# A change to a kernel

A Trainium2 kernel in Tile. Each change is traced through the code before it is run; then its result is given, and at the end why.

## The inputs

From the reference program:

~~~python
D_MODEL = 1024
BATCH = 1
SEQ = 256
DEPTH = 2
CTX_LEN = 256
GRID_W = 64
GLA_HEADS = 4
GLA_KEY = D_MODEL // 2
GLA_VAL = D_MODEL
GLA_DK = GLA_KEY // GLA_HEADS
GLA_DV = GLA_VAL // GLA_HEADS
GLA_GATE_RANK = 16
GLA_TAU = 16.0
GLA_CHUNK = 64
MLA_HEADS = D_MODEL // 128
MLA_Q_RANK = 3 * D_MODEL // 8
MLA_KV_RANK = D_MODEL // 4
MLA_NOPE = 128
MLA_ROPE = 64
MLA_V = 128
MLA_SCALE = (MLA_NOPE + MLA_ROPE) ** -0.5
ROPE_F = MLA_ROPE // 4
ROPE_BASE = 10000.0
Q_BLOCK = 128
CONV_CH = D_MODEL
CONV_WIDTH = 31
D_FF = 128 * ((8 * D_MODEL // 3 + 127) // 128)
FFN_CONV_WIDTH = 3
DN_ALPHA = (2.0 * DEPTH) ** 0.25
DN_BETA = (8.0 * DEPTH) ** -0.25
NORM_EPS = 1e-6
IN_SPLITS = (GLA_KEY, GLA_KEY, GLA_VAL, GLA_VAL, GLA_GATE_RANK, GLA_GATE_RANK,
             MLA_Q_RANK, MLA_KV_RANK, MLA_ROPE, 2 * CONV_CH, 3 * D_MODEL)
N_IN = sum(IN_SPLITS)
kernel_name = 'hybrid_gla_mla_conformer_dit_trunk'
~~~

The reference program's inputs, by name, type and shape:

~~~text
x: float32 [1, 256, 1024]
c: float32 [1, 1024]
ctx: float32 [1, 256, 1024]
c_ctx: float32 [1024]
w_ada: float32 [2, 1024, 6144]
b_ada: float32 [2, 6144]
w_in: float32 [2, 1024, 8928]
b_in: float32 [2, 8928]
gla_wa_f: float32 [2, 16, 512]
gla_ba_f: float32 [2, 512]
gla_wa_b: float32 [2, 16, 512]
gla_ba_b: float32 [2, 512]
gla_norm_g: float32 [2, 1024]
gla_wo: float32 [2, 1024, 1024]
mla_q_norm: float32 [2, 384]
mla_kv_norm: float32 [2, 256]
mla_wuq: float32 [2, 384, 1536]
mla_wukv: float32 [2, 256, 2048]
mla_wo: float32 [2, 1024, 1024]
conv_dw: float32 [2, 31, 1024]
conv_db: float32 [2, 1024]
conv_ln_g: float32 [2, 1024]
conv_ln_b: float32 [2, 1024]
conv_wo: float32 [2, 1024, 1024]
w_out: float32 [2, 1024, 1024]
ln1_g: float32 [2, 1024]
ln1_b: float32 [2, 1024]
ffn_wup: float32 [2, 1024, 5632]
ffn_dw: float32 [2, 3, 5632]
ffn_db: float32 [2, 5632]
ffn_wdown: float32 [2, 2816, 1024]
ln2_g: float32 [2, 1024]
ln2_b: float32 [2, 1024]
~~~

## The kernel

This version passes the check below. Parts that the changes do not touch are left out, as marked.

~~~python
from contextlib import ExitStack, contextmanager, nullcontext
import numpy as np
import concourse.bass as bass
import concourse.tile as tile
from concourse import mybir
F32 = mybir.dt.float32
F32R = mybir.dt.float32r
U8 = mybir.dt.uint8
AF = mybir.ActivationFunctionType
ALU = mybir.AluOpType
AX = mybir.AxisListType
P = 128
L = 2
CTX = 256
T = 512
NCOL = 63
NF = 22
ALPHA = (2.0 * L) ** 0.25
EPS = 1e-6
TAU = 16.0
MSCALE = 192.0 ** -0.5
C_FB, C_K, C_Q, C_CQ, C_CKV, C_KR, C_CONV, C_R, C_GATE = 0, 1, 5, 9, 12, 14, 15, 31, 39
_o = 0
VO = {}
for _n, _w in (("b_in", NCOL), ("b_ada", 48), ("gng", 8), ("qn", 3), ("kvn", 2), ("cdw", 248), ("cdb", 8),
               ("clg", 8), ("clb", 8), ("l1g", 8), ("l1b", 8), ("l2g", 8), ("l2b", 8), ("fdw", 132), ("fdb", 44)):
    VO[_n] = _o
    _o += _w
NV = _o
CO = {}
_o = 0
for _n, _w in (("ident", 128), ("ones", 128), ("o1024", 128), ("triF", 128),
               ("triB", 128), ("sF", 128), ("sB", 128), ("perm", 128), ("ropeC", 256), ("ropeS", 256), ("sel", 2),
               ("o16", 2)):
    CO[_n] = _o
    _o += _w
NC_ = _o
def host_consts():
    c = np.zeros((P, NC_), np.float32)
    def put(n, a):
        c[:, CO[n]:CO[n] + a.shape[1]] = a
    i = np.arange(P)
    put("ident", np.eye(P, dtype=np.float32))
    put("ones", np.ones((P, P), np.float32))
    put("o1024", np.full((P, P), 1.0 / 1024, np.float32))
    put("triF", (i[:, None] <= i[None, :]).astype(np.float32) / TAU)
    put("triB", (i[:, None] >= i[None, :]).astype(np.float32) / TAU)
    put("sF", (i[:, None] > i[None, :]).astype(np.float32) / TAU)
    put("sB", (i[:, None] < i[None, :]).astype(np.float32) / TAU)
    pm = np.zeros((P, P), np.float32)
    for o in range(P):
        if (o // 16) % 2 == 0:
            pm[o + 16, o] = -1.0
        else:
            pm[o - 16, o] = 1.0
    put("perm", pm)
    t = np.arange(256)
    inv = np.float32(10000.0) ** (np.float32(-2.0) * np.arange(16, dtype=np.float32) / np.float32(32.0))
    pos = np.stack([t // 64, t % 64]).astype(np.float32)
    ch = np.arange(P) % 64
    ang = pos[ch // 32][:, :] * inv[ch % 16][:, None]
    put("ropeC", np.cos(ang).astype(np.float32))
    put("ropeS", np.sin(ang).astype(np.float32))
    sel = np.zeros((P, 2), np.float32)
    for j in range(4):
        for m in range(2):
            sel[32 * j + m, m] = 1.0
    put("sel", sel)
    put("o16", np.full((P, 2), 1.0 / TAU, np.float32))
    m = np.zeros((P, 7, P), np.float32)
    for li, s in enumerate((64, 32, 16, 8, 4, 2, 1)):
        m[:, li] = (i[:, None] // (2 * s) == i[None, :] // (2 * s)) & (i[:, None] // s != i[None, :] // s)
    return c, m
def host_pack(inp):
    f = {k: np.asarray(v) for k, v in inp.items()}
    out = {}
    x = np.concatenate([f["ctx"][0], f["x"][0]], 0)
    out["xT"] = x.T.reshape(8, P, T)
    cc = np.stack([f["c_ctx"], f["c"][0]], -1)
    out["cT"] = cc.reshape(8, P, 2).transpose(1, 0, 2)
    def cols(w, fill):
        z = lambda n, v=0.0: np.full(w.shape[:-1] + (n,), v, np.float32)
        sl = lambda a, b: w[..., a:b]
        fb = [sl(3072, 3088), z(1, fill), z(15), sl(3088, 3104), z(1, fill), z(15)]
        parts = fb + fb
        parts += [sl(512, 1024), sl(0, 512), sl(3104, 3488), sl(3488, 3744), sl(3744, 3808), sl(3744, 3808)]
        for i in range(8):
            parts += [sl(3808 + i * P, 3808 + (i + 1) * P), sl(4832 + i * P, 4832 + (i + 1) * P)]
        parts += [sl(2048, 3072), sl(5856, 8928)]
        return np.concatenate(parts, -1)
    def blocked(w):
        l, k, n = w.shape
        return w.reshape(l, k // P, P, n // P, P).transpose(0, 3, 2, 1, 4).reshape(l, n // P, P, k)
    def fm(v):
        return v.reshape(L, -1, P).transpose(0, 2, 1)
# ... lines 96 to 99 left out
    up = f["ffn_wup"].reshape(L, 1024, 2, NF, P).transpose(0, 1, 3, 2, 4).reshape(L, 1024, 2 * NF * P)
    out["w_up"] = blocked(up)
    out["w_down"] = blocked(f["ffn_wdown"])
    uq = f["mla_wuq"].reshape(L, 3, P, 4, 2, 192)
    uq = np.concatenate([uq[..., 0, :P], uq[..., 1, :P], uq[..., 0, P:], uq[..., 1, P:]], -1)
    out["w_uq"] = uq.reshape(L, 3, P, 4, 3, P).transpose(0, 3, 2, 4, 1, 5).reshape(L, 4, P, 1152)
    kv = f["mla_wukv"].reshape(L, 2, P, 4, 2, 2, P)
    kn = kv[..., 0, :].transpose(0, 3, 2, 4, 1, 5).reshape(L, 4, P, 512)
    vv = kv[..., 1, :].transpose(0, 3, 2, 1, 4, 5).reshape(L, 4, P, 512)
    out["w_ukv"] = np.concatenate([kn, vv], -1)
    wa = np.zeros((L, P, 512), np.float32)
    for r0 in (0, 64):
        wa[:, r0:r0 + 16] = f["gla_wa_f"]
        wa[:, r0 + 16] = f["gla_ba_f"]
        wa[:, r0 + 32:r0 + 48] = f["gla_wa_b"]
        wa[:, r0 + 48] = f["gla_ba_b"]
    out["wa"] = wa
    out["v_b"] = f["b_in"][:, None, 1024:2048]
    vec = np.zeros((L, P, NV), np.float32)
    def put(n, a):
        vec[:, :, VO[n]:VO[n] + a.shape[2]] = a
    put("b_in", fm(cols(f["b_in"], 1.0)))
    put("b_ada", fm(f["b_ada"]))
    put("gng", fm(f["gla_norm_g"]))
    put("qn", fm(f["mla_q_norm"]))
    put("kvn", fm(f["mla_kv_norm"]))
    put("cdw", f["conv_dw"].reshape(L, 31, 8, P).transpose(0, 3, 2, 1).reshape(L, P, 248))
    put("cdb", fm(f["conv_db"]))
    put("clg", fm(f["conv_ln_g"]))
    put("clb", fm(f["conv_ln_b"]))
    put("l1g", fm(f["ln1_g"]))
    put("l1b", fm(f["ln1_b"]))
    put("l2g", fm(f["ln2_g"]))
    put("l2b", fm(f["ln2_b"]))
    put("fdw", f["ffn_dw"].reshape(L, 3, 2, NF, P).transpose(0, 4, 3, 2, 1).reshape(L, P, 132))
    put("fdb", f["ffn_db"].reshape(L, 2, NF, P).transpose(0, 3, 2, 1).reshape(L, P, 44))
    out["vec"] = vec
    out["cst"], out["lmask"] = host_consts()
    return {k: np.ascontiguousarray(v) for k, v in out.items()}
class Nul:
    shape = (P, T)
    def __getattr__(self, n):
        return self
    def __call__(self, *a, **k):
        return self
    def __getitem__(self, i):
        return self
    def __enter__(self):
        return self
    def __exit__(self, *a):
        return False
class Trunk:
    PFD, PFS = 3, 2
    BOOST = 400
    LATER = 600
    RC = (1.0, 2.4, 1.8)
    def __init__(self, tc, a, out, ctx, plan, dbg=None):
        self.a, self.out = a, out
        self.dbg = dbg or {}
        self.cnt = 0
        self.bg, self.inbg = [], False
        self.plan, self.noted, self.nul = plan, [], Nul()
        if plan is None:
            self.tc = self.nc = self.cp = self.vp = self.wr = self.wh = self.wl = self.sp = self.bp = self.hp = self.nul
            self.stp = self.sm = self.pg = self.pm = self.dp = self.a = self.out = self.nul
            self.dbg = {}
            return
        self.nc, self.tc = tc.nc, tc
        self.wi, self.wnext, self.wraw, self.wready = 0, [0, 0], {}, {}
        pool = lambda name, bufs, **k: ctx.enter_context(tc.tile_pool(name=name, bufs=bufs, **k))
        self.cp = pool("cp", 1)
        self.vp = pool("vp", 2)
        self.wr = pool("wr", 4)
        self.wh = pool("wh", 3)
        self.wl = pool("wl", 3)
        self.sp = pool("sp", 13)
        self.bp = pool("bp", 28)
        self.hp = pool("hp", 2)
        self.stp = pool("stp", 6)
        self.sm = pool("sm", 8)
        self.pg = pool("pg", 2, space=bass.MemoryType.PSUM)
        self.pm = pool("pm", 6, space=bass.MemoryType.PSUM)
        self.dp = pool("dp", 1, space=bass.MemoryType.DRAM)
    def nm(self, s):
        self.cnt += 1
        return f"{s}{self.cnt}"
    def s(self, n="s", dt=F32):
        return self.sp.tile([P, T], dt, tag="s", name=self.nm(n))
    def d(self, n="d", dt=F32):
        return self.bp.tile([P, 2, T], dt, tag="d", name=self.nm(n))
    def psg(self):
        return self.pg.tile([P, T], F32, tag="g", name=self.nm("pg"))
    def psm(self):
        return self.pm.tile([P, T], F32, tag="m", name=self.nm("pm"))
    def small(self, w):
        return self.sm.tile([P, w], F32, tag=f"sm{w}", name=self.nm("sm"))
    def dump(self, name, ap):
        if name in self.dbg:
            self.nc.sync.dma_start(self.dbg[name], ap)
    def vec(self, n, i=0, w=1):
        o = VO[n] + i
        return self.v[:, o:o + w]
    def c(self, n):
        w = {"ropeC": 256, "ropeS": 256, "sel": 2, "o16": 2}.get(n, 128)
        return self.cst[:, CO[n]:CO[n] + w]
    def wload(self, *key, raw=False):
        if self.plan is None:
            self.noted.append(key + (raw,))
            return self.nul, self.nul
        i = self.wi
        assert self.plan[i] == key + (raw,)
        self.wi += 1
        while self.wnext[0] <= min(i + self.PFD, len(self.plan) - 1):
            self.wfetch(self.wnext[0])
            self.wnext[0] += 1
        while self.wnext[1] <= min(i + self.PFS, len(self.plan) - 1):
            self.wsplit(self.wnext[1])
            self.wnext[1] += 1
        return self.wready.pop(i)
    def wfetch(self, i):
        *key, c0, n, raw = self.plan[i]
        src = self.a[key[0]]
        for k in key[1:]:
            src = src[k]
        t = self.wr.tile([P, 1024], F32, tag="wr", name=self.nm("wr"))
        self.nc.sync.dma_start(t[:, :n], src[:, c0:c0 + n])
        self.wraw[i] = t
    def first(self):
        return self.tc.high_priority(self.BOOST)
    @contextmanager
    def later(self):
        if self.plan is None:
            yield
            return
        p = self.tc.cur_priority
        self.tc.cur_priority = p + self.LATER
        yield
        self.tc.cur_priority = p + (self.tc.cur_priority - p - self.LATER)
    def wsplit(self, i):
        nc = self.nc
        *key, c0, n, raw = self.plan[i]
        t = self.wraw.pop(i)
        if raw:
            self.wready[i] = t, None
            return
        hi = self.wh.tile([P, 1024], F32R, tag="wh", name=self.nm("wh"))
        lo = self.wl.tile([P, 1024], F32R, tag="wl", name=self.nm("wl"))
        with self.first():
            nc.scalar.copy(hi[:, :n], t[:, :n])
            nc.vector.tensor_tensor(lo[:, :n], t[:, :n], hi[:, :n].bitcast(F32), ALU.subtract)
        self.wready[i] = hi, lo
    def mm3(self, ps, pairs):
        n = len(pairs)
        for i, (wh, wl, xh, xl) in enumerate(pairs):
            self.nc.tensor.matmul(ps, wh, xh, start=(i == 0), stop=False)
            self.nc.tensor.matmul(ps, wh, xl, start=False, stop=False)
            self.nc.tensor.matmul(ps, wl, xh, start=False, stop=(i == n - 1))
    def split(self, src, n, bias=None, names="x"):
        nc = self.nc
        w = self.d(names, F32R)
        hi, lo = w[:, 0, :], w[:, 1, :]
        nc.scalar.copy(hi[:, :n], src)
        nc.vector.tensor_tensor(lo[:, :n], src, hi[:, :n].bitcast(F32), ALU.subtract)
        return hi, lo
    def proj(self, col, c0, n):
        self.tick()
        wh, wl = self.wload("w_in", self.l, col, 0, 1024)
        ps = self.psg()
        self.mm3(ps[:, :n], [(wh[:, k * P:(k + 1) * P], wl[:, k * P:(k + 1) * P],
                              self.xh[k][:, c0:c0 + n], self.xl[k][:, c0:c0 + n]) for k in range(8)])
        return ps[:, :n]
    def square(self, which, m, yh, yl, n):
        self.tick()
        wh, wl = self.wload("w_sq", self.l, which, m, 0, 1024)
        ps = self.psg()
        self.mm3(ps[:, :n], [(wh[:, k * P:(k + 1) * P], wl[:, k * P:(k + 1) * P],
                              yh[k][:, :n], yl[k][:, :n]) for k in range(8)])
        return ps[:, :n]
    def sumsq(self, ps, x, i, last):
        nc = self.nc
        n = x.shape[-1]
        q = self.s("sq")
        nc.scalar.activation(q[:, :n], x, AF.Square)
        nc.tensor.matmul(ps[:, :n], self.c("ones"), q[:, :n], start=(i == 0), stop=last)
    def rstd(self, ps, nf, n):
        nc = self.nc
        nb = n // P
        dg = self.s("dg")
        idb = self.c("ident").unsqueeze(1).to_broadcast([P, nb, P])
        dg3 = dg[:, :n].rearrange("p (b t) -> p b t", t=P)
        nc.vector.tensor_tensor(dg3, ps[:, :n].rearrange("p (b t) -> p b t", t=P), idb, ALU.mult)
        va = self.small(4)
        nc.vector.tensor_reduce(va[:, :nb], dg3, AX.X, ALU.add)
        nc.vector.tensor_scalar(va[:, :nb], va[:, :nb], 1.0 / nf, EPS, ALU.mult, ALU.add)
        rs = self.small(4)
        nc.gpsimd.tensor_tensor(rs[:, :nb], va[:, :nb], self.mhalf[:, :nb], ALU.pow)
        nc.vector.tensor_tensor(dg3, idb, rs[:, :nb].unsqueeze(2).to_broadcast([P, nb, P]), ALU.mult)
        ps2 = self.psm()
        nc.tensor.matmul(ps2[:, :n], self.c("ones"), dg[:, :n], start=True, stop=True)
        return ps2[:, :n]
    def centre(self, r, n):
        nc = self.nc
        acc = self.s("macc")
        nc.vector.tensor_tensor(acc[:, :n], r[0][:, :n], r[1][:, :n], ALU.add)
        for i in range(2, 8):
            nc.vector.tensor_tensor(acc[:, :n], acc[:, :n], r[i][:, :n], ALU.add)
        ps = self.psm()
        nc.tensor.matmul(ps[:, :n], self.c("o1024"), acc[:, :n], start=True, stop=True)
        pv = self.psm()
        for i in range(8):
# ... lines 310 to 312 left out
    def ada_bg(self, l, blocks, mod):
        nc = self.nc
        for b in blocks:
            pa = self.psm()
            for q in range(4):
                raw = self.wload("w_ada", l, b, q, 0, 1024, raw=True)[0]
                for x in range(2):
                    k = 2 * q + x
                    j = k % 4
                    nc.tensor.matmul(pa[32 * j:32 * j + 32, :], self.sc[:, k, :], raw[:, x * T:(x + 1) * T],
                                     start=(k < 4), stop=(k >= 4))
                if q < 3:
                    yield
            self.ada_out(l, b, mod, pa)
            yield
    def ada_out(self, l, b, mod, pa):
        nc = self.nc
        av = self.s("av")
        nc.scalar.copy(av, pa)
        pt = self.psm()
        for i in range(4):
            nc.tensor.transpose(pt[:, i * P:(i + 1) * P], av[:, i * P:(i + 1) * P], self.c("ident"))
        p4 = pt.rearrange("p (i j m) -> p i j m", j=4, m=32)[:, :, :, 0:2].rearrange("p i j m -> p i m j")
        dst = mod[:, b * 4:b * 4 + 4, :]
        nc.vector.tensor_reduce(dst, p4, AX.X, ALU.add)
        ba = self.vecs[l][:, VO["b_ada"] + b * 4:VO["b_ada"] + b * 4 + 4].unsqueeze(2).to_broadcast([P, 4, 2])
        nc.vector.scalar_tensor_tensor(dst, dst, 1.0 if b // 2 in (1, 4) else 0.0, ba, ALU.add, ALU.add)
    def newmod(self):
        return self.vp.tile([P, 48, 2], F32, tag="mod", name=self.nm("mod"))
# ... lines 342 to 355 left out
    def finish(self, gen):
        self.inbg = True
        for _ in gen:
            pass
        self.inbg = False
    def modulate(self, x, i, base, ns):
        nc = self.nc
        xm = self.s("xm")
        n = 256 * ns
        for s in range(ns):
            st = s if ns == 2 else 1
            h = slice(s * 256, s * 256 + 256)
            nc.vector.tensor_scalar(xm[:, h], x[:, h], self.mod[:, (base + 1) * 8 + i, st:st + 1],
                                    self.mod[:, base * 8 + i, st:st + 1], ALU.mult, ALU.add)
        return self.split(xm[:, :n], n, names="xm")
# ... lines 371 to 394 left out
    def lsb(self, d, b):
        h, t = b
        return self.ls[t][:, d, h * P:(h + 1) * P]
# ... lines 398 to 459 left out
    def state(self, old, el, kd, v):
        nc = self.nc
        ps = self.psm()
        nc.tensor.matmul(ps[:, :256], kd, v, start=True, stop=True)
        st = self.stp.tile([P, 256], F32, tag="st", name=self.nm("st"))
        if old is None:
            nc.scalar.copy(st, ps[:, :256])
        else:
            nc.vector.scalar_tensor_tensor(st, old, el, ps[:, :256], ALU.mult, ALU.add)
        return st
    def values(self, h):
        nc = self.nc
        w = [self.wload("w_v", self.l, h, c * 1024, 1024) for c in range(2)]
        v = self.d("v")
        for half in range(2):
            ps = self.psg()
            for t in range(2):
                tt = half * 2 + t
                self.mm3(ps[:, t * 256:(t + 1) * 256],
                         [(self.xh[k][:, tt * P:(tt + 1) * P], self.xl[k][:, tt * P:(tt + 1) * P],
                           w[k // 4][0][:, (k % 4) * 256:(k % 4 + 1) * 256],
                           w[k // 4][1][:, (k % 4) * 256:(k % 4 + 1) * 256]) for k in range(8)])
            with self.first():
                nc.vector.tensor_tensor(
                    v[:, half, :].rearrange("p (t e) -> p t e", t=2), ps.rearrange("p (t e) -> p t e", t=2),
                    self.vb[:, h // 2, (h % 2) * 256:(h % 2 + 1) * 256].unsqueeze(1).to_broadcast([P, 2, 256]), ALU.add)
        return [v[:, t // 2, (t % 2) * 256:(t % 2 + 1) * 256] for t in range(4)]
    def qscaled(self, out, ps, h):
        self.nc.vector.tensor_scalar(out, ps, self.vec("b_in", C_Q + h), 128.0 ** -0.5, ALU.add, ALU.mult)
    def gla_proj(self, heads):
# ... lines 490 to 508 left out
        for h in heads:
            ys[h] = self.d("y")
            for e in range(2):
                ps = self.proj(C_R + 2 * h + e, T - n, n)
                with self.first():
                    nc.scalar.activation(ys[h][:, e, :n], ps, AF.Silu, bias=self.vec("b_in", C_R + 2 * h + e))
        return kq, kc, vs, ys
    def gla_unit(self, heads, kq, kc, vs, ys):
        nc = self.nc
        l1 = self.last
        if l1:
            blocks = [(h, t) for h in heads for t in (2, 3)]
            cblocks = [(h, t) for h in heads for t in (0, 1)]
        else:
            blocks = [(heads[0], t) for t in range(4)]
        S = {}
        att, qe, ec = self.inside(kq, blocks)
        kd = self.kdecay(kq[:, 0, :], blocks)
        col = {b: i for i, b in enumerate(blocks)}
        kdb = lambda d, b: kd[:, d, col[b] * P:(col[b] + 1) * P]
        elb = lambda d, b: ec[:, d, col[b] * P + (P - 1) * (1 - d):col[b] * P + (P - 1) * (1 - d) + 1]
        if l1:
            ckd = self.kdecay(kc, cblocks)
            pe = self.psm()
            for d in range(2):
                for i, b in enumerate(cblocks):
                    nc.tensor.matmul(pe[:, 4 * d + i:4 * d + i + 1], self.lsb(d, b), self.c("o16")[:, :1],
                                     start=True, stop=True)
            ce = self.small(8)
            nc.scalar.activation(ce, pe[:, :8], AF.Exp)
            ccol = {b: i for i, b in enumerate(cblocks)}
        for h in heads:
            for d, order in ((0, (0, 1, 2)), (1, (1, 0, 3))):
                st = None
                nxt = {0: (1, 2, 3), 1: (0, 3, 2)}[d]
                for t, to in zip(order, nxt):
                    b = (h, t)
                    if l1 and t < 2:
                        st = self.state(st, ce[:, 4 * d + ccol[b]:4 * d + ccol[b] + 1],
                                        ckd[:, d, ccol[b] * P:(ccol[b] + 1) * P], vs[h][t])
                    else:
                        st = self.state(st, elb(d, b), kdb(d, b), vs[h][t])
                    S[d, h, to] = st
        pos = []
        for e in range(2):
            po = self.psm()
            es = slice(e * P, (e + 1) * P)
            for i, (h, t) in enumerate(blocks):
                cs = slice(i * P, (i + 1) * P)
                prs = [(vs[h][t][:, es], att[:, cs])]
                for d in range(2):
                    if (d, h, t) in S:
                        prs.append((S[d, h, t][:, es], qe[:, d, cs]))
                for j, (a, b) in enumerate(prs):
                    nc.tensor.matmul(po[:, cs], a, b, start=(j == 0), stop=(j == len(prs) - 1))
            pos.append(po)
        ob = self.d("o")
        pq = self.psm()
# ... lines 567 to 569 left out
        rs = self.rstd(pq, 256, T)
        nh = len(heads)
        w = T // nh
        for i, h in enumerate(heads):
            cs = slice(i * w, (i + 1) * w)
            y = ys[h]
            for e in range(2):
                nc.vector.scalar_tensor_tensor(ob[:, e, cs], ob[:, e, cs], self.vec("gng", 2 * h + e), rs[:, cs],
                                               ALU.mult, ALU.mult)
                nc.vector.tensor_tensor(y[:, e, :w], y[:, e, :w], ob[:, e, cs], ALU.mult)
                self.gy.append(y[:, e, :w])
    def conv_bg(self):
        nc = self.nc
        ns = 1 if self.last else 2
        n = 256 * ns
        v3 = lambda ap: ap.rearrange("p (s t) -> p s t", s=ns)
        for pair in range(4):
            tiles = (2 * pair, 2 * pair + 1)
            hs, cvs = [], []
            for i in tiles:
                ps = self.proj(C_CONV + 2 * i + 1, T - n, n)
                sg = self.s("sg")
                with self.first():
                    nc.scalar.activation(sg[:, :n], ps, AF.Sigmoid, bias=self.vec("b_in", C_CONV + 2 * i + 1))
                h = self.hp.tile([P, 2, 286], F32, tag=f"h{i % 2}", name=self.nm("h"))
                nc.vector.memset(h[:, :, 0:15], 0.0)
                nc.vector.memset(h[:, :, 271:286], 0.0)
                ps = self.proj(C_CONV + 2 * i, T - n, n)
                with self.first():
                    nc.vector.scalar_tensor_tensor(h[:, :ns, 15:271], v3(ps), self.vec("b_in", C_CONV + 2 * i),
                                                   v3(sg[:, :n]), ALU.add, ALU.mult)
                cv = self.s("cv")
                nc.scalar.activation(v3(cv[:, :n]), h[:, :ns, 0:256], AF.Identity,
                                     scale=self.vec("cdw", i * 31), bias=self.vec("cdb", i))
                hs.append(h)
                cvs.append(cv)
            yield
            for tap in range(1, 31):
                for i, h, cv in zip(tiles, hs, cvs):
                  with self.later():
                    nc.vector.scalar_tensor_tensor(v3(cv[:, :n]), h[:, :ns, tap:tap + 256],
                                                   self.vec("cdw", i * 31 + tap), v3(cv[:, :n]), ALU.mult, ALU.add)
                yield
            for i, cv in zip(tiles, cvs):
                self.cv[i] = self.dp.tile([P, T], F32, tag=self.nm("cvd"), name=self.nm("cvd"))
                nc.sync.dma_start(self.cv[i][:, :n], cv[:, :n])
    def conv_norm(self, n):
        nc = self.nc
        cv = []
        for i in range(8):
            if i % 2 == 0:
                pr = self.d("cvr")
            nc.sync.dma_start(pr[:, i % 2, :n], self.cv[i][:, :n])
            cv.append(pr[:, i % 2, :n])
        rs = self.centre(cv, n)
        yh, yl = [], []
        for i in range(8):
            t = cv[i]
            nc.vector.scalar_tensor_tensor(t[:, :n], t[:, :n], self.vec("clg", i), rs, ALU.mult, ALU.mult)
            nc.scalar.activation(t[:, :n], t[:, :n], AF.Silu, bias=self.vec("clb", i))
            a, b = self.split(t[:, :n], n, names="cy")
            yh.append(a)
            yl.append(b)
        return yh, yl
    def rms(self, col, nt, c0, n, g):
        nc = self.nc
        xs = []
        pq = self.psm()
        for i in range(nt):
            ps = self.proj(col + i, c0, n)
            x = self.s("lr")
            with self.first():
                nc.scalar.activation(x[:, :n], ps, AF.Identity, bias=self.vec("b_in", col + i))
            self.sumsq(pq, x[:, :n], i, i == nt - 1)
            xs.append(x)
        rs = self.rstd(pq, nt * P, n)
        out = []
        for i in range(nt):
            nc.vector.scalar_tensor_tensor(xs[i][:, :n], xs[i][:, :n], self.vec(g, i), rs, ALU.mult, ALU.mult)
            out.append(self.split(xs[i][:, :n], n, names="ln"))
        return out
    def rope(self, x):
        nc = self.nc
        ps = self.psm()
        nc.tensor.matmul(ps[:, :256], self.c("perm"), x, start=True, stop=True)
        t = self.s("rp")
        nc.vector.tensor_tensor(t[:, :256], ps[:, :256], self.c("ropeS"), ALU.mult)
        nc.vector.tensor_tensor(x, x, self.c("ropeC"), ALU.mult)
        nc.vector.tensor_tensor(x, x, t[:, :256], ALU.add)
    def mla_low(self):
        nc = self.nc
        n = 256 if self.last else T
        self.cq = self.rms(C_CQ, 3, T - n, n, "qn")
        self.ckv = self.rms(C_CKV, 2, 0, T, "kvn")
        ps = self.proj(C_KR, 0, T)
        kr = self.s("kr")
        with self.first():
            nc.scalar.activation(kr, ps, AF.Identity, bias=self.vec("b_in", C_KR))
        self.rope(kr[:, 256:])
        self.kr = self.split(kr, T, names="kr")
    def low(self, w, off, nk, x, n):
        self.tick()
        ps = self.psg()
        self.mm3(ps[:, :n], [(w[0][:, off + k * P:off + (k + 1) * P], w[1][:, off + k * P:off + (k + 1) * P],
                              x[k][0][:, :n], x[k][1][:, :n]) for k in range(nk)])
        return ps[:, :n]
    def mla_proj(self, p):
        nc = self.nc
        n = 256 if self.last else T
        w = self.wload("w_uq", self.l, p, 0, 768)
        wr = self.wload("w_uq", self.l, p, 768, 384)
        qn = [self.split(self.low(w, hh * 384, 3, self.cq, n), n, names="qn") for hh in range(2)]
        ps = self.low(wr, 0, 3, self.cq, n)
        qr = self.s("qr")
        with self.first():
            nc.scalar.copy(qr[:, :n], ps)
        self.rope(qr[:, n - 256:n])
# ... lines 687 to 690 left out
        for half in range(2):
            ps = self.psg()
            for t in range(2):
                ts = slice((half * 2 + t) * P, (half * 2 + t + 1) * P)
                self.mm3(ps[:, t * 256:(t + 1) * 256],
                         [(self.ckv[k][0][:, ts], self.ckv[k][1][:, ts],
                           w[0][:, 512 + k * 256:768 + k * 256], w[1][:, 512 + k * 256:768 + k * 256])
                          for k in range(2)])
            vs.append(self.split(ps, T, names="vv"))
        return qn, qr, kn, vs
    def mla_pair(self, p, qn, qr, kn, vs):
        nc = self.nc
        n = 256 if self.last else T
        streams = [1] if self.last else [1, 0]
        pr = {(hh, st): self.softmax(hh, st, qn, qr, kn) for hh in range(2) for st in streams}
        my = self.d("my")
        for hh in range(2):
            po = self.psm()
            for st in streams:
                q0 = 0 if self.last else st * 256
                nk = T if st else 256
# ... lines 712 to 728 left out
            self.my.append(my[:, hh, :n])
    def softmax(self, hh, st, qn, qr, kn):
        nc = self.nc
        q0 = 0 if self.last else st * 256
# ... lines 733 to 755 left out
    def gate_tile(self, i):
        nc = self.nc
        n = 256 if self.last else T
        ps = self.proj(C_GATE + i, T - n, n)
        gt = self.s("gs")
        with self.first():
            nc.scalar.activation(gt[:, :n], ps, AF.Sigmoid, bias=self.vec("b_in", C_GATE + i))
        self.gate[i] = self.dp.tile([P, T], F32, tag=self.nm("gd"), name=self.nm("gd"))
        nc.sync.dma_start(self.gate[i][:, :n], gt[:, :n])
    def merge(self, br, which, yh, yl, n):
        nc = self.nc
        for m in range(8):
# ... lines 768 to 778 left out
            if br < 2:
                self.acc[m] = self.dp.tile([P, T], F32, tag=self.nm("acc"), name=self.nm("acc"))
                nc.sync.dma_start(self.acc[m][:, :n], gt[:, :n])
            else:
                self.acc[m] = self.split(gt[:, :n], n, names="ay")
    def residual(self, ps, m, gate, ns):
        nc = self.nc
        n = 256 * ns
# ... lines 787 to 797 left out
    def norm_out(self, r, g, b, ns, base, final=False, mod=None):
# ... lines 799 to 803 left out
        if not final:
            dst = [self.dp.tile([P, T], F32, tag=f"x{self.nm('d')}", name=self.nm("xd")) for _ in range(8)]
# ... lines 806 to 822 left out
    def mixer(self):
# ... lines 824 to 828 left out
        self.cv, self.acc, self.gy, self.my = [None] * 8, [None] * 8, [], []
# ... lines 830 to 857 left out
        self.merge(2, 2, yh, yl, n)
        ys = self.acc
        r = []
        for m in range(8):
            ps = self.square(3, m, [y[0] for y in ys], [y[1] for y in ys], n)
            r.append(self.residual(ps, m, 2, n // 256))
        self.norm_out(r, "l1g", "l1b", n // 256, 3)
    def ffn(self):
        nc = self.nc
        ns = 1 if self.last else 2
        n = 256 * ns
        v3 = lambda ap: ap.rearrange("p (s t) -> p s t", s=ns)
        hid = []
        for j in range(NF):
            us = []
            for x in range(2):
                col = 2 * j + x
                self.tick()
                wh, wl = self.wload("w_up", self.l, col, 0, 1024)
                ps = self.psm()
                self.mm3(ps[:, :n], [(wh[:, k * P:(k + 1) * P], wl[:, k * P:(k + 1) * P],
                                      self.xh[k][:, :n], self.xl[k][:, :n]) for k in range(8)])
                u = self.s("u")
                nc.scalar.activation(u[:, :n], ps[:, :n], AF.Identity, scale=self.vec("fdw", col * 3 + 1),
                                     bias=self.vec("fdb", col))
                u3, p3 = v3(u[:, :n]), v3(ps[:, :n])
                nc.vector.scalar_tensor_tensor(u3[:, :, 1:], p3[:, :, :255], self.vec("fdw", col * 3), u3[:, :, 1:],
                                               ALU.mult, ALU.add)
                nc.vector.scalar_tensor_tensor(u3[:, :, :255], p3[:, :, 1:], self.vec("fdw", col * 3 + 2),
                                               u3[:, :, :255], ALU.mult, ALU.add)
                us.append(u)
            nc.scalar.activation(us[0][:, :n], us[0][:, :n], AF.Silu)
            nc.vector.tensor_tensor(us[1][:, :n], us[0][:, :n], us[1][:, :n], ALU.mult)
            hid.append(self.split(us[1][:, :n], n, names="hd"))
        r = []
        for m in range(8):
            ps = self.psg()
            prs = []
            for c0, ck in ((0, 8), (8, 8), (16, 6)):
                wh, wl = self.wload("w_down", self.l, m, c0 * P, ck * P)
                prs += [(wh[:, k * P:(k + 1) * P], wl[:, k * P:(k + 1) * P], hid[c0 + k][0][:, :n], hid[c0 + k][1][:, :n])
                        for k in range(ck)]
            self.mm3(ps[:, :n], prs)
            r.append(self.residual(ps[:, :n], m, 5, ns))
        return r
    def run(self):
        nc = self.nc
        self.cst = self.cp.tile([P, NC_], F32, name="cst")
        nc.sync.dma_start(self.cst, self.a["cst"])
        self.lmask = self.cp.tile([P, 7, P], U8, name="lmask")
        lm = self.d("lm").rearrange("p a b -> p (a b)")[:, :7 * P]
        nc.sync.dma_start(lm, self.a["lmask"].rearrange("p a b -> p (a b)"))
        nc.vector.tensor_copy(self.lmask.rearrange("p a b -> p (a b)"), lm)
        self.mhalf = self.cp.tile([P, 4], F32, name="mhalf")
        nc.vector.memset(self.mhalf, -0.5)
        self.sc = self.cp.tile([P, 8, 32], F32, name="sc")
        nc.vector.memset(self.sc, 0.0)
        ct = self.cp.tile([P, 8, 2], F32, name="ct")
        nc.sync.dma_start(ct, self.a["cT"])
        nc.scalar.activation(self.sc[:, :, 0:2], ct, AF.Silu)
        vecs = self.vecs = []
        for l in range(L):
            v = self.vp.tile([P, NV], F32, tag="vec", name=f"vec{l}")
            nc.sync.dma_start(v, self.a["vec"][l])
            vecs.append(v)
        for l in range(L):
            self.l, self.last, self.v = l, l == L - 1, vecs[l]
            if l == 0:
                self.mod = self.newmod()
                self.finish(self.ada_bg(0, (0, 2, 1, 3), self.mod))
                mod1 = self.newmod()
                self.xsrc = [self.a["xT"][i] for i in range(8)]
                self.xh, self.xl = [], []
                for i in range(8):
                    x = self.s("x")
                    nc.sync.dma_start(x, self.a["xT"][i])
                    a, b = self.modulate(x, i, 0, 2)
                    self.xh.append(a)
                    self.xl.append(b)
                self.bg.append([self.ada_bg(0, range(4, 12), self.mod), 0.4, 0.0])
            self.mixer()
            if l == 0:
                self.bg.append([self.ada_bg(1, range(12), mod1), 1.0, 0.0])
            r = self.ffn()
            if self.last:
                self.norm_out(r, "l2g", "l2b", 1, None, final=True)
            else:
                self.norm_out(r, "l2g", "l2b", 2, 0, mod=mod1)
def build(tc, a, out, dbg=None):
    with ExitStack() as ctx:
        first = Trunk(None, None, None, None, None)
        first.run()
        Trunk(tc, a, out, ctx, first.noted, dbg).run()
def kernel(**inputs):
    import concourse.bacc as _bacc
    from concourse.bass_utils import run_bass_kernel_spmd as _run
    nc = _bacc.Bacc("TRN2", target_bir_lowering=False, num_devices=1)
    arrays, aps = {}, {}
    for name, v in host_pack(inputs).items():
        arrays[f"in_{name}_dram"] = v
        aps[name] = nc.dram_tensor(f"in_{name}_dram", v.shape, mybir.dt.from_np(v.dtype), kind="ExternalInput").ap()
    out = nc.dram_tensor("out_0_dram", (8, P, 256), F32, kind="ExternalOutput").ap()
    with tile.TileContext(nc) as tc:
        build(tc, aps, out)
    r = _run(nc, [arrays], core_ids=[0])
    o = r.results[0]["out_0_dram"]
    return np.ascontiguousarray(o.reshape(1024, 256).T[None])
~~~

## The check

Each version is built for the chip and then run in the instruction-level simulator with its race detector on. The run must end, and the outputs must be finite and agree with the reference within bounds. A version can fail by a data race, a semaphore race, a deadlock, NaN or inf, wrong values, a read of memory that it has not written, or a refusal by the build. The simulator fills memory that was never written with NaN and refuses most reads of bytes that still belong to an earlier tile. Tile gives a tile its slot at its first write; tiles of one tag take their slots in the order in which the code first writes them, while other ready work may be reordered; a deadlock over slots is found when the kernel is built.

## Change 1, to the kernel above

~~~diff
--- before.py
+++ after.py
@@ -1,4 +1,5 @@
-from contextlib import ExitStack, contextmanager, nullcontext
+import heapq
+from contextlib import ExitStack, contextmanager
 import numpy as np
 import concourse.bass as bass
 import concourse.tile as tile
@@ -136,6 +137,220 @@
     out["vec"] = vec
     out["cst"], out["lmask"] = host_consts()
     return {k: np.ascontiguousarray(v) for k, v in out.items()}
+class Op:
+    __slots__ = ("eng", "call", "cost", "prio", "succ", "wait", "ready", "allocs", "tiles", "table", "idx")
+class Order:
+    LAT = {"PE": 0.22, "DVE": 0.12, "ACT": 0.14, "POOL": 0.12, "SP": 2.0}
+    RATE = 330e3
+    def __init__(self, tc):
+        self.tc, self.nc = tc, tc.nc
+        self.ops, self.off = [], 0
+        self.acc, self.tagof, self.cap, self.users = {}, {}, {}, {}
+        for name, eng in (("tensor", "PE"), ("vector", "DVE"), ("scalar", "ACT"), ("gpsimd", "POOL"), ("sync", "SP")):
+            setattr(self, name, Proxy(self, eng, getattr(self.nc, name)))
+    @contextmanager
+    def shifted(self, by):
+        self.off += by
+        yield
+        self.off -= by
+    @staticmethod
+    def box(ap):
+        d = [tuple(x) for x in ap.ap]
+        row = d[0][0]
+        if ap.tensor._space == bass.MemoryType.DRAM or row <= 0:
+            return 0, P, 0, 1 << 30
+        p0, f0 = divmod(ap.offset, row)
+        return p0, p0 + d[0][1], f0, f0 + 1 + sum(st * (n - 1) for st, n in d[1:])
+    def add(self, eng, method, name, args, kw):
+        args = list(args)
+        if name == "matmul":
+            outs, ins = [args[0]], args[1:3]
+        else:
+            outs = [args.pop(0)] if args else [kw["out"]]
+            outs += [kw[k] for k in ("accum_out",) if kw.get(k) is not None]
+            ins = args + [kw[k] for k in ("in_", "bias", "scale") if k in kw]
+            if name == "copy_predicated":
+                ins = ins + outs
+            args = outs[:1] + args
+        ins = [x for x in ins if isinstance(x, bass.AP)]
+        op = Op()
+        op.eng, op.idx, op.call = eng, len(self.ops), (method, args, kw)
+        op.prio = op.idx + self.off
+        op.succ, op.wait, op.ready, op.allocs, op.tiles, op.table = [], 0, 0.0, [], [], None
+        op.cost = self.cost(op, eng, name, outs, ins, args, kw)
+        deps = set()
+        for aps, write in ((ins, False), (outs, True)):
+            for ap in aps:
+                t = ap.tensor
+                if not hasattr(t, "tag_meta"):
+                    continue
+                k = ap.name
+                b = self.box(ap)
+                if k not in self.acc:
+                    self.acc[k] = []
+                    tag = t.cap_key
+                    self.tagof[k], self.cap[tag] = tag, t.tag_meta.bufs
+                    self.users[k] = 0
+                    op.allocs.append(k)
+                hist = self.acc[k]
+                for q in range(len(hist) - 1, -1, -1):
+                    o, w, c = hist[q]
+                    if (write or w) and c[0] < b[1] and b[0] < c[1] and c[2] < b[3] and b[2] < c[3]:
+                        deps.add(o)
+                if write:
+                    hist[:] = [h for h in hist if not (b[0] <= h[2][0] and h[2][1] <= b[1] and b[2] <= h[2][2]
+                                                       and h[2][3] <= b[3])]
+                hist.append((op.idx, write, b))
+                if k not in op.tiles:
+                    op.tiles.append(k)
+                    self.users[k] += 1
+        deps.discard(op.idx)
+        for o in deps:
+            self.ops[o].succ.append(op.idx)
+        op.wait = len(deps)
+        self.ops.append(op)
+    def cost(self, op, eng, name, outs, ins, args, kw):
+        n = 1
+        for ap in outs[:1] + ins[:1]:
+            m = 1
+            for x in ap.shape[1:]:
+                m *= x
+            n = max(n, m)
+        if eng == "PE":
+            n = 1
+            for x in outs[0].shape[1:]:
+                n *= x
+            if name == "transpose":
+                return 0.11
+            if ins[0].dtype == F32R:
+                return n / 2400 + 0.003
+            w = ins[0].shape[-1]
+            if w <= 32:
+                return n / 2400 * 1.15 + 0.01
+            return max(4 * (n / 2400 + 0.003), 0.42 if n < 32 else 0.0)
+        psum = any(getattr(a.tensor, "_space", None) == bass.MemoryType.PSUM for a in outs + ins)
+        ptr = sum(1 for a in ins[1:] if len(a.shape) == 2 and a.shape[1] == 1)
+        if eng == "DVE":
+            if name == "reciprocal":
+                return 0.065 + n * 0.0083
+            if name in ("tensor_scalar", "tensor_copy", "memset") and not psum:
+                return 0.065 + n * 0.00053 + 0.06 * ptr
+            return 0.068 + n * 0.00104 + 0.06 * ptr
+        if eng == "ACT":
+            f = [a for a in list(args) + list(kw.values()) if isinstance(a, AF)]
+            if f and f[0] not in (AF.Copy, AF.Identity, AF.Square, AF.Abs):
+                op.table = {AF.Exp: "e", AF.Ln: "l", AF.Sigmoid: "s", AF.Silu: "u"}[f[0]]
+            return 0.1 + n * 0.000833 + 0.09 * ptr
+        if eng == "POOL":
+            return 0.96
+        return 0.06
+    def emit(self):
+        ops = self.ops
+        order = self.plan()
+        with self.tc.manual_schedule():
+            for i in order:
+                method, args, kw = ops[i].call
+                method(*args, **kw)
+    def plan(self):
+        ops, inf = self.ops, float("inf")
+        queue = {}
+        for op in ops:
+            for k in op.allocs:
+                queue.setdefault(self.tagof[k], []).append((op.idx, k))
+        head = {t: 0 for t in queue}
+        free = {t: [0.0] * self.cap[t] for t in queue}
+        left = dict(self.users)
+        done = {k: 0.0 for k in left}
+        engs = ("PE", "DVE", "ACT", "POOL", "SP")
+        now = {e: 0.0 for e in engs}
+        fut = {e: [] for e in engs}
+        cur = {e: [] for e in engs}
+        held = {}
+        dma = 0.0
+        table = None
+        order = []
+        def offer(op):
+            t = op.ready
+            for k in op.allocs:
+                tag = self.tagof[k]
+                if queue[tag][head[tag]][0] != op.idx or not free[tag]:
+                    held.setdefault(tag, []).append(op)
+                    return
+                t = max(t, free[tag][0])
+            heapq.heappush(fut[op.eng], (t, op.prio, op.idx))
+        def retry(tag):
+            for op in held.pop(tag, ()):
+                offer(op)
+        for op in ops:
+            if op.wait == 0:
+                offer(op)
+        while len(order) < len(ops):
+            best = None
+            for e in engs:
+                f, c, n = fut[e], cur[e], now[e]
+                while f and f[0][0] <= n:
+                    t, p, i = heapq.heappop(f)
+                    heapq.heappush(c, (p, i, t))
+                if c:
+                    s = n
+                elif f:
+                    s = f[0][0]
+                else:
+                    continue
+                if best is None or s < best[0]:
+                    best = (s, e)
+            s, e = best
+            f, c = fut[e], cur[e]
+            while f and f[0][0] <= s:
+                t, p, i = heapq.heappop(f)
+                heapq.heappush(c, (p, i, t))
+            p, i, t = heapq.heappop(c)
+            op = ops[i]
+            ok = all(queue[self.tagof[k]][head[self.tagof[k]]][0] == i and free[self.tagof[k]]
+                     and free[self.tagof[k]][0] <= s for k in op.allocs)
+            if not ok:
+                offer(op)
+                continue
+            for k in op.allocs:
+                heapq.heappop(free[self.tagof[k]])
+                head[self.tagof[k]] += 1
+            cost = op.cost
+            if op.table and op.table != table:
+                cost += 1.3
+                table = op.table
+            end = s + cost
+            now[e] = end
+            if e == "SP":
+                a = [x for x in op.call[1] if isinstance(x, bass.AP)]
+                nb = 4
+                for x in a[0].shape:
+                    nb *= x
+                dma = max(dma, s) + nb / self.RATE
+                end = dma
+            order.append(i)
+            lat = self.LAT[e]
+            for j in op.succ:
+                q = ops[j]
+                q.ready = max(q.ready, end + (lat if q.eng != e or e == "SP" else (0.06 if e != "PE" else 0.0)))
+                q.wait -= 1
+                if q.wait == 0:
+                    offer(q)
+            for k in op.tiles:
+                left[k] -= 1
+                done[k] = max(done[k], end + lat)
+                if left[k] == 0:
+                    heapq.heappush(free[self.tagof[k]], done[k])
+                    retry(self.tagof[k])
+            for k in op.allocs:
+                retry(self.tagof[k])
+        self.end = max(now.values())
+        return order
+class Proxy:
+    def __init__(self, order, eng, real):
+        self.order, self.eng, self.real = order, eng, real
+    def __getattr__(self, name):
+        method = getattr(self.real, name)
+        return lambda *a, **k: self.order.add(self.eng, method, name, a, k)
 class Nul:
     shape = (P, T)
     def __getattr__(self, n):
@@ -160,11 +375,11 @@
         self.bg, self.inbg = [], False
         self.plan, self.noted, self.nul = plan, [], Nul()
         if plan is None:
-            self.tc = self.nc = self.cp = self.vp = self.wr = self.wh = self.wl = self.sp = self.bp = self.hp = self.nul
+            self.nc = self.cp = self.vp = self.wr = self.wh = self.wl = self.sp = self.bp = self.hp = self.nul
             self.stp = self.sm = self.pg = self.pm = self.dp = self.a = self.out = self.nul
             self.dbg = {}
             return
-        self.nc, self.tc = tc.nc, tc
+        self.nc = Order(tc)
         self.wi, self.wnext, self.wraw, self.wready = 0, [0, 0], {}, {}
         pool = lambda name, bufs, **k: ctx.enter_context(tc.tile_pool(name=name, bufs=bufs, **k))
         self.cp = pool("cp", 1)
@@ -225,16 +440,9 @@
         self.nc.sync.dma_start(t[:, :n], src[:, c0:c0 + n])
         self.wraw[i] = t
     def first(self):
-        return self.tc.high_priority(self.BOOST)
-    @contextmanager
+        return self.nc.shifted(-self.BOOST)
     def later(self):
-        if self.plan is None:
-            yield
-            return
-        p = self.tc.cur_priority
-        self.tc.cur_priority = p + self.LATER
-        yield
-        self.tc.cur_priority = p + (self.tc.cur_priority - p - self.LATER)
+        return self.nc.shifted(self.LATER)
     def wsplit(self, i):
         nc = self.nc
         *key, c0, n, raw = self.plan[i]
@@ -606,9 +814,10 @@
             yield
             for tap in range(1, 31):
                 for i, h, cv in zip(tiles, hs, cvs):
-                  with self.later():
-                    nc.vector.scalar_tensor_tensor(v3(cv[:, :n]), h[:, :ns, tap:tap + 256],
-                                                   self.vec("cdw", i * 31 + tap), v3(cv[:, :n]), ALU.mult, ALU.add)
+                    with self.later():
+                        nc.vector.scalar_tensor_tensor(v3(cv[:, :n]), h[:, :ns, tap:tap + 256],
+                                                       self.vec("cdw", i * 31 + tap), v3(cv[:, :n]),
+                                                       ALU.mult, ALU.add)
                 yield
             for i, cv in zip(tiles, cvs):
                 self.cv[i] = self.dp.tile([P, T], F32, tag=self.nm("cvd"), name=self.nm("cvd"))
@@ -947,7 +1156,9 @@
     with ExitStack() as ctx:
         first = Trunk(None, None, None, None, None)
         first.run()
-        Trunk(tc, a, out, ctx, first.noted, dbg).run()
+        trunk = Trunk(tc, a, out, ctx, first.noted, dbg)
+        trunk.run()
+        trunk.nc.emit()
 def kernel(**inputs):
     import concourse.bacc as _bacc
     from concourse.bass_utils import run_bass_kernel_spmd as _run
~~~

### Trace

1. The diff by hunk.
- Imports: `heapq` in, `nullcontext` out.
- New `Op`, `Order`, `Proxy`: every engine call is recorded, ordered by `plan()`, then emitted under `manual_schedule()`. This touches every pool tag (`g` 2 slots, `m` 6, `s` 13, `d` 28, and so on).
- `Trunk.__init__`: `self.nc = Order(tc)`; `self.tc` is gone.
- `first` and `later` become `self.nc.shifted(...)`.
- Conv taps: indentation only.
- `build`: `trunk.nc.emit()` after `run()`.

2. Names and the dry pass. With `plan is None`, `self.nc` is `Nul`, so `shifted` returns an object with `__enter__` and `__exit__`. In `Trunk`, `self.tc` is used by no printed line after the change. `emit()` runs inside `with ExitStack()`, so the pools are open. Operands are unchanged, so engine legality is too. `nullcontext` has no printed user. This part closes.

3. Byte dependencies. Reads are checked against earlier writes, writes against all earlier accesses: `if (write or w) and c[0] < b[1] ...`. A covering write prunes history, and the pruned operations are already its predecessors. An in-place operation records its own read first, and `deps.discard(op.idx)` removes the self-edge. Each predecessor decrements `wait` after it is placed, so every overlapping pair is emitted in code order. Ordinary RAW, WAR and WAW close here.

4. Does every access to a tile follow the operation that takes its slot? Slot handling sits only in `if k not in self.acc: ... op.allocs.append(k)`. Only the first operation in code order gets `allocs`, and `offer` holds only operations with `allocs`. A later operation has a direct edge to it only if its box overlaps.
- `h`, first trip: memset of `[:, :, 0:15]` has box 0 to 0+1+286+14 = 301. Memset of `[:, :, 271:286]` has 271 to 572. These overlap, so the second memset follows the allocator. The projection write 15 to 271 also overlaps 0 to 301. Closed by bounding boxes.
- `split`: `lo` is disjoint from `hi`, but its subtract reads `hi[:, :n]`. Closed.

5. The same question for PSUM tiles.
- `ada_bg`: `pa[32 * j:32 * j + 32, :]`. k=0 has partitions 0..32, k=1 has 32..64, k=2 64..96, k=3 96..128. None overlap; only k=0 carries `allocs`. k=1 waits for `raw` and `sc` alone.
- `ada_out`: four transposes at columns 0..128, 128..256, 256..384, 384..512. Only the first allocates; the rest wait only for `av` and the identity.
- `values`: `ps[:, 0:256]` then `ps[:, 256:512]`; only the first allocates.
- `gla_unit`: `po[:, cs]` with four blocks of 128 columns; only block 0 allocates. Blocks 1, 2 and 3 start from `att` and `vs`.
The question stays open: can one of these run while its allocator is held?

6. `plan()` by hand on `gla_unit`, layer 0, where `blocks` has four entries. The six `state` calls take six `m` tiles, since the loops give three steps for d=0 and three for d=1. Each matmul is `kd` times `v` and does not wait for the previous state; the vector engine frees each tile later. Then `po` for e=0 is next in tag `m`.
- `offer(po block 0)`: `queue[tag][head[tag]][0] != op.idx or not free[tag]` puts it into `held` while an earlier `m` tile is unallocated or all six slots are taken.
- `offer(po block 1)`: `op.allocs` is empty, so it goes straight to `fut["PE"]` once `att` and `vs` are ready.
- If a state matmul is itself held for a slot, PE has no earlier ready work, and the heap yields `po` block 1. The acceptance test `ok = all(... for k in op.allocs)` is vacuously true, so it is placed. Nothing decrements `free`.
How `inside` and `kdecay` time `att` and `kd` is left out. Their code precedes the states, so readiness is plausible but not shown.

7. A second route to the same event does not need those lines. For `pa`, allocation follows code order within `m`, shared with rstd, rope, state, ffn and others. Whenever an earlier `m` tile waits on a vector or scalar result, `pa` k=0 is held. Raw weights are fetched up to three loads ahead (`PFD`) and need no split, so k=1, 2 and 3 are ready. They have smaller `prio` than later projections, so an otherwise waiting PE takes them. Background `ada_bg` covers 8 blocks in one queue and 12 in the other, besides the four `pt` transposes per block.

8. What emission then does. Tile gives a slot at the first write in the emitted order, and `manual_schedule()` presents that order. An early `po` or `pa` write takes a slot which `plan()` still counts as free, or asks for one while all six tiles have users still to come. In the second case the release needs operations emitted later, and these may depend on PE operations behind the blocked write. If every holder's release does, that is a cycle over slots. In the first case the planner later places a seventh live `m` tile and reaches the same cycle. A planner count that equals real occupancy everywhere would need no early write at all.

9. Accumulation bits. The Trainium skill's PSUM page states that a first matmul clears the bits of its whole 2 KiB bank on the quadrants written, so another open group's next matmul overwrites. `po` blocks share one bank and all 128 partitions. Block 2 has `att`, `S[0]`, `S[1]`; `S[1, h, 2]` is the last state made. If PE reaches block 2 before it is ready, block 3's `start=(j == 0)` has no edge to block 2 and may be placed between. Block 2's last product would then replace its sum. `values` has the same shape if `w[1]` is late. On the chip that gives finite wrong values; it is a separate fault that would be seen only if the build completes. `pa` groups lie in different quadrants, so they are immune to this one.

10. Remaining places. The `v` halves, `cvr` halves and `pe` columns also have disjoint later writers, so the slot gap covers SBUF tags too; `d` has 28 slots, so pressure is lower. DRAM tiles use a whole-tensor box, so their stores and loads remain ordered. `mod` has two tiles for two slots, so early writes there do no harm.

11. Weighing. Step 4's gap makes slot accounting wrong whenever a non-first disjoint writer overtakes its held allocator, and steps 6 and 7 show frequent openings with only six `m` slots. The slot cycle would be met at build, before the fault of step 9 could be observed. Both depend on modelled timing and on partly unseen lines, so some chance of passing remains. The forecast is a deadlock over slots, with wrong values the next candidate.

Verdict before the run: it deadlocks (chance of passing: 27 in 100).

### Result

The version deadlocked.

~~~text
DeadlockException: Deadlock detected!
Tile pg107_206 (needed by I-3416, InstMatmult from kernel.py::253) is waiting for a slot of tag 'g' of pool 'pg' (bufs=2); all of that tag's slots are held by pg106_205, pg92_191.
Tile wr109_208 (needed by I-3450, InstDMACopy from kernel.py::253) is waiting for a slot of tag 'wr' of pool 'wr' (bufs=4); all of that tag's slots are held by wr101_200, wr104_203, wr33_132, wr97_196.
If the tiles on a line above must be live at the same time, raise bufs= for their tag or give some of them another tag.
  line 1171, in kernel: with tile.TileContext(nc) as tc:
~~~

## Trying a fix

Step 4's gap, at the `values` tile of step 5: the message's pg106 and pg107 are likely its two halves, and a second column group can be emitted before its allocator. Step 7 likely accounts for wr33, a raw weight. Step 9's open groups need bank order too.

~~~diff
--- before.py
+++ after.py
@@ -147,4 +147,5 @@
         self.ops, self.off = [], 0
         self.acc, self.tagof, self.cap, self.users = {}, {}, {}, {}
+        self.born = {}
         for name, eng in (("tensor", "PE"), ("vector", "DVE"), ("scalar", "ACT"), ("gpsimd", "POOL"), ("sync", "SP")):
             setattr(self, name, Proxy(self, eng, getattr(self.nc, name)))
@@ -161,4 +162,6 @@
             return 0, P, 0, 1 << 30
         p0, f0 = divmod(ap.offset, row)
+        if ap.tensor._space == bass.MemoryType.PSUM:
+            return p0, p0 + d[0][1], 0, 1 << 30
         return p0, p0 + d[0][1], f0, f0 + 1 + sum(st * (n - 1) for st, n in d[1:])
     def add(self, eng, method, name, args, kw):
@@ -193,4 +196,5 @@
                     self.users[k] = 0
                     op.allocs.append(k)
+                deps.add(self.born.setdefault(k, op.idx))
                 hist = self.acc[k]
                 for q in range(len(hist) - 1, -1, -1):
~~~

Every access now follows its tile's allocator, so `free` and `head` match the emitted slots. The full-width PSUM box keeps groups in one bank in code order, which also closes step 9, while the four quadrants of `pa` stay independent. All new edges run forward in code order, so they form no cycle by themselves. The risk is a stall over slots in left-out code, or a recording slip that the deadlock hid. Chance of passing: 83 in 100.

The patched version passed the check.

The pass confirms that the accounting slip is gone; neither hunk ran alone, so it does not show step 9's fault. The patch cures, and orders somewhat more than needed: in `plan()` a disjoint later access waits for its allocator's modelled end, and accesses to disjoint columns of one PSUM tile on the same partitions keep code order where one of them writes. The forecast's "stay independent" is false of `pa`: `born` puts k=1, 2 and 3 behind k=0. The reading of wr33 as a raw weight rests on left-out lines of `mixer` and on `tick`, which is not printed; no run shows it. The patched version was not run on a chip.

## Why change 1 failed

Tile gives a slot at the first write emitted, while `plan()` charges it to the first operation in code order. A write to a disjoint region has no `allocs` and may lack any edge to that operation, and it could then be emitted first. Before the change Tile ordered the instructions and gave the slots itself, so no second count could disagree with it. As is settled of this failure, the build stops while the instructions are being ordered, so no program exists and nothing reaches a chip.

The trace in hindsight. Step 4 decided it, and step 5 named the `values` columns that the message likely shows. Step 7 is too wide: "Whenever an earlier `m` tile waits on a vector or scalar result, `pa` k=0 is held". By `offer`, it is held only if an earlier `m` tile is still unallocated or no slot is free; an allocated tile that waits holds nothing back while a slot is free. Step 8 is too sure of its first case: an early write that takes a slot still counted as free leads to a cycle only if further tiles fill the tag before the count is put right, and the release then depends on operations emitted behind the blocked write.

Steps 6 to 8 and 11 centred on `m` with six slots; the pool tags reported are `g`, with two, and `wr`, with four. Step 6 leaned on the left-out `inside` and `kdecay`. Its "the vector engine frees each tile later" is false for two of the six states: with `old is None`, `nc.scalar.copy(st, ps[:, :256])` is the reader. Step 4's 15 to 271 is the slice; with `ns = 2` the box of that write is 15 to 557, and the overlap stands.

The result settles that the build deadlocks. Step 9's accumulation fault was never seen in a run; the patched version closes it through the full-width PSUM box.

To carry over. When a hand-written scheduler replaces Tile's ordering, check that the planner charges each slot at the write that is emitted first. Either every other write to the tile, disjoint ones too, is placed after the charged operation, or the planner charges whichever write it places first.
